# A change to a kernel

A Trainium2 kernel in raw Bass. Each change is traced through the code before it is run; then its result is given, and at the end why.

## The inputs

From the reference program:

~~~python
D_MODEL = 1024
BATCH = 1
SEQ = 512
DEPTH = 1
HEAD_DIM = 64
N_ATTN_HEADS = 8
ATTN_WIDTH = N_ATTN_HEADS * HEAD_DIM
N_SGU_GROUPS = 8
SGU_GROUP_DIM = 64
SGU_WIDTH = N_SGU_GROUPS * SGU_GROUP_DIM
MIX_WIDTH = ATTN_WIDTH + SGU_WIDTH
IN_WIDTH = 3 * ATTN_WIDTH + 2 * SGU_WIDTH
DILATION_PATTERNS = ((128, 1), (512, 4), (2048, 16))
SGU_CHUNK = 128
ROPE_THETA = 500000.0
ROT_DIM = HEAD_DIM // 4
N_GROUPS = 4
EXPERTS_PER_GROUP = 8
TOP_K = 2
EXPERT_FF = 256
LN_EPS = 1e-5
NEG_INF = -1e30
DEEPNORM_ALPHA = (2 * DEPTH) ** 0.25
DEEPNORM_BETA = (8 * DEPTH) ** -0.25
DEPTH_2 = 2
GRID_W = 64
CTX_LEN = 256
N_EVEN = (DEPTH_2 + 1) // 2
N_ODD = DEPTH_2 // 2
EPS = 1e-6
ROPE_BASE = 10000.0
CHUNK = 128
Q_BLOCK = 128
RET_HEADS = 8
RET_DK = 64
RET_DV = 64
RET_WIDTH = RET_HEADS * RET_DV
SSD_HEADS = 8
SSD_HEADDIM = 64
SSD_INNER = SSD_HEADS * SSD_HEADDIM
SSD_GROUPS = 2
SSD_STATE = 128
SSD_CONV = 5
CONV_CH = SSD_INNER + 2 * SSD_GROUPS * SSD_STATE
MLA_HEADS = 16
def setup_inputs(seed=0):
    out = dict(first_inputs(seed))
    for name, value in second_inputs(seed + 1).items():
        if name != "x":
            out[name + "_2"] = value
    return out
def setup_inputs(seed=0):
    import zlib
    import numpy as np
    out = dict(_drawn_inputs(seed))
    spreads = {}
    factors = {'sgu_ln_b': 7.937,
     'b_group': 8.0,
     'b_expert': 8.0,
     'ssd_conv_b_2': 6.224,
     'ssd_d_2': 8.0,
     'ssd_norm_w_2': 8.0,
     'ret_gn_w_2': 8.0,
     'mla_q_norm_w_2': 8.0,
     'mla_kv_norm_w_2': 8.0,
     'final_norm_w_2': 2.79}
    for name, (base, spread) in spreads.items():
        noise = np.random.default_rng([zlib.crc32(name.encode()), seed]).standard_normal(out[name].shape)
        drawn = base * np.exp(spread * noise) if base else spread * noise
        out[name] = jnp.asarray(drawn.astype(out[name].dtype))
    for name, factor in factors.items():
        out[name] = (out[name] * factor).astype(out[name].dtype)
    return out
~~~

## The kernel

This version passes the check below. Parts that the changes do not touch are left out, as marked.

~~~python
import numpy as np
import concourse.bass as bass
from concourse import mybir
P = 128
F32 = mybir.dt.float32
F32R = mybir.dt.float32r
I32 = mybir.dt.int32
U32 = mybir.dt.uint32
NTILE = 16
ALU = mybir.AluOpType
ACT = mybir.ActivationFunctionType
AX = mybir.AxisListType.X
# ... lines 13 to 15 left out
EPS1, EPS2 = 1e-5, 1e-6
# ... lines 17 to 47 left out
FOLLOWS = dict(
    score2=("score", 32), o2=("o", 4), p2_T=("prob_T", 32), qk6_T=("qk_T", 8), k_nope=("qk6_T", 12), kv_s=("kv_r", 6),
    y_s=("y_r", 6), sc_s=("raw_r", 6), outp0=("out1", 8), outp1=("outp0", 12), gu0=("up", 32),
    gu1=("gu0", 88), down0=("down", 32), down1=("down0", 72), mixed_T=("mix_T", 4), conv_in=("gproj", 12), zproj=("conv_in", 16),
# ... lines 52 to 71 left out
    pT_dve=("masked", 32), q_pe_low=("conv", 8), h2=("h1", 4), result=("h2", 4), combined=("logit", 4), selected=("chosen", 1),
    token_ids=("selected", 1), conv_w=("wsp_m", 1), log_a=("conv_w", 1), cums_used=("log_a", 1), neg_cum=("cums_used", 1))
class Lane:
    def __init__(self, e, own):
        self.e, self.own, self.passed, self.raised, self.tally, self.last = e, own, {}, {}, {}, None
    def wait_ge(self, sig, value):
        if value > 0 and sig.base + value > self.passed.get(sig.sem.name, 0):
            self.e.wait_ge(sig.sem, sig.base + value)
            self.passed[sig.sem.name] = sig.base + value
    def settle(self):
        if self.last:
            self.wait_ge(*self.last)
    def up(self, ins, sig):
        sig = sig or self.own
        assert sig.before is None or self.raised[sig.before[0]] == sig.before[1]
        n = self.raised[sig.name] = self.raised.get(sig.name, 0) + 1
        self.last = (sig, n)
        return ins.then_inc(sig.sem, 1)
    def tt(self, dst, a, b, op, inc=None):
        return self.up(self.e.tensor_tensor(dst, a, b, op), inc)
    def ts(self, dst, a, s1, s2, op0, op1=None, inc=None):
        if op1 is None:
            return self.up(self.e.tensor_scalar(dst, a, s1, None, op0), inc)
        return self.up(self.e.tensor_scalar(dst, a, s1, s2, op0, op1), inc)
    def stt(self, dst, a, s, b, op0, op1, inc=None):
        return self.up(self.e.scalar_tensor_tensor(dst, a, s, b, op0, op1), inc)
    def red(self, dst, a, op, neg=False, inc=None):
        return self.up(self.e.tensor_reduce(dst, a, AX, op, negate=neg), inc)
    def recip(self, dst, a, inc=None):
        return self.up(self.e.reciprocal(dst, a), inc)
    def copy(self, dst, src, inc=None):
        return self.up(self.e.tensor_copy(dst, src), inc)
    def fn(self, dst, src, f, inc=None, **kw):
        return self.up(self.e.activation(dst, src, f, **kw), inc)
    def cast(self, dst, src, inc=None):
        return self.up(self.e.copy(dst, src), inc)
    def mul(self, dst, src, by, inc=None):
        return self.up(self.e.mul(dst, src, by), inc)
    def acc(self, out, pairs, inc=None):
# ... lines 111 to 114 left out
    def each(self, outs, inc=None):
# ... lines 116 to 123 left out
class Chain:
    def __init__(self, lane):
        self.lane = lane
    def tt(self, *a, **k):
        self.lane.settle()
        return self.lane.tt(*a, **k)
    def ts(self, *a, **k):
        self.lane.settle()
        return self.lane.ts(*a, **k)
    def stt(self, *a, **k):
        self.lane.settle()
        return self.lane.stt(*a, **k)
# ... lines 136 to 148 left out
    def __init__(self, name, sem, base, before=None):
        self.name, self.sem, self.base, self.before = name, sem, base, before
# ... lines 151 to 171 left out
def program(nc, A, out):
    S = Sems(nc, FOLLOWS)
# ... lines 174 to 181 left out
    gate, sm = at("gate", 7792, 2048), at("sm", 9840, 292)
# ... lines 183 to 204 left out
    hl = H[:, 0:4096].rearrange("p (t d) -> p t d", t=4)
    ht = H[:, :].rearrange("p (t d) -> p t d", t=6)
    ss = sm[:, 280:292]
# ... lines 208 to 268 left out
    def ffn_pieces(l):
# ... lines 270 to 273 left out
        for g in range(11):
            st.append(("gate", [g]))
            if g > 1 and g % 2:
                st.append(("down", [g - 2, g - 1]))
            elif g == 1:
                st.append(("down", [0]))
            st.append(("up", [g]))
        st.append(("down", [9, 10]))
        for what, gs in st:
            STEPS[l].append((what, gs, len(U)))
            if what == "down":
# ... lines 285 to 287 left out
            for g in gs:
                hi = wHP[l][(len(U) - FFN[l]) % 3]
                if what == "down":
                    piece(A["w_ffn_down_2"][l][256 * g:256 * g + 256, :], (S(f"down{l}"), n_dn), hi)
# ... lines 292 to 313 left out
    for n, u in enumerate(U):
        u["slot"], u["turn"] = n % 4, 16 * (n // 4 + 1)
        u["raw"] = ring[:, 2048 * (n % 4):2048 * (n % 4) + u["k"] * u["n"]]
        if u["hi"] is not None:
# ... lines 318 to 333 left out
    def landed(x, n):
        x.wait_ge(S(f"piece{U[n]['slot']}"), U[n]["turn"])
        return cut(U[n], U[n]["raw"])
    def high(a, n, *after):
        u = U[n]
        landed(a, n)
        if u["hi_free"]:
            a.wait_ge(*u["hi_free"])
        for x in after:
            a.wait_ge(*x)
        a.cast(u["hi"], u["raw"], inc=S("high"))
    def low(v, n):
        u = U[n]
        v.wait_ge(S("high"), u["ord"])
        v.tt(u["low"], u["raw"], u["hi"].bitcast(F32), ALU.subtract, inc=S("low"))
    def high_part(a, n, q):
        u, s_ = U[n], slice(512 * q, 512 * q + 512)
        landed(a, n)
        a.cast(u["hi"][:, s_], u["raw"][:, s_], inc=S("high") if q == 3 else None)
    def low_part(g, n, q):
        u, s_ = U[n], slice(512 * q, 512 * q + 512)
        g.wait_ge(S("high"), u["ord"])
        g.tt(u["low"][:, s_], u["raw"][:, s_], u["hi"][:, s_].bitcast(F32), ALU.subtract, inc=S("low_p") if q == 3 else None)
    def parts(p, n):
        p.wait_ge(S("low_p" if U[n]["pool"] else "low"), U[n]["low_ord"])
        return cut(U[n], U[n]["hi"]), cut(U[n], U[n]["low"])
    def ask(v):
        v.wait_ge(S("val"), v.raised[S("arg").name])
    def answer(a, dst, src, f, **kw):
        a.wait_ge(S("arg"), a.raised.get(S("val").name, 0) + 1)
        a.fn(dst, src, f, inc=S("val"), **kw)
    def count(x, name):
        return x.raised.get(S(name).name, 0)
    def rope(v, x, heads, width, r0, half, cs, sn, u, w, inc):
        xr = x.rearrange("p (h d) -> p h d", d=width)[:, :, r0:r0 + 2 * half].rearrange("p h (a f) -> p h a f", a=2)
        uu = u[:, 0:heads * 2 * half].rearrange("p (h a f) -> p h a f", a=2, f=half)
        ww = w[:, 0:heads * 2 * half].rearrange("p (h a f) -> p h a f", a=2, f=half)
        shape = [P, heads, 2, half]
        v.settle()
        v.tt(uu, xr, cs.unsqueeze(1).unsqueeze(1).to_broadcast(shape), ALU.mult)
        v.tt(ww, xr, sn.unsqueeze(1).unsqueeze(1).to_broadcast(shape), ALU.mult)
# ... lines 375 to 394 stand in the diff
    early = [[gate[:, :], AT[:, 4096:6144]], [R[:, 8192:10240], MIX[:, 0:2048]]]
    def ada_fetch(s, c):
        s.wait_ge(S("ada_row"), c - 1)
        for r in range(2):
            s.e.dma_start(early[c % 2][r].rearrange("p (k n) -> p k n", k=4),
                          A["w_ada_2"][c // 12][512 * r:512 * r + 512, 512 * (c % 12):512 * (c % 12) + 512].rearrange("(k p) n -> p k n", p=P)).then_inc(
                S(f"ada_w{c % 2}").sem, 16)
    def ada_weights(p, c):
        if c < 16:
            p.wait_ge(S(f"ada_w{c % 2}"), 32 * (c // 2 + 1))
            return [x.rearrange("p (k n) -> p k n", k=4) for x in early[c % 2]]
        return [landed(p, ADA[c - 16] + r) for r in range(2)]
    arow, sel24 = H[:, 4224:4736], H[:, 5168:5200]
    cTv = H[:, 4736:5168].rearrange("p (k s) -> p k s", k=8)
    ada_bank = lambda l: 5 - l
    def ada_pe(p, c):
        if c < 24:
            w, b, q = ada_weights(p, c), ada_bank(c // 12), c % 12
            p.wait_ge(S("bcol"), 1)
            for i in range(2):
                for j in range(4):
                    k = 2 * j + i
                    ins = p.e.matmul(PS[32 * j:32 * j + 32, 512 * b:512 * b + 512], cTv[:, k, 22 - 2 * q:54 - 2 * q], w[k // 4][:, k % 4, :],
                                     start=q == 0 and i == 0, stop=q == 11 and i == 1)
            p.up(ins, S("ada_row"))
        if c in (12, 24):
            p.wait_ge(S("ada_copy"), c // 12)
            p.each([(bk(ada_bank(c // 12 - 1), 24, 24 * b), arow[:, 128 * b:128 * b + 128], sel24[:, 0:24]) for b in range(4)], S("ada_T"))
    def ada_act(a, c):
        if c in (11, 23):
            a.wait_ge(S("ada_row"), c + 1)
            a.wait_ge(S("ada_T"), c // 12)
            a.cast(arow, bk(ada_bank(c // 12)), inc=S("ada_copy"))
    def ada_dve(v, c):
        if c in (12, 24):
            l = c // 12 - 1
            cut4 = lambda x: x.rearrange("p (c b) -> p c b", b=4)
            v.wait_ge(S("ada_T"), l + 1)
            for b in range(4):
                v.tt(adav[l].rearrange("p (c b) s -> p c b s", b=4)[:, :, b, :], bk(ada_bank(l), 24, 24 * b).rearrange("p (c s) -> p c s", s=2),
                     cut4(bcol[:, 48 * l:48 * l + 48])[:, :, b].unsqueeze(2).to_broadcast([P, 12, 2]), ALU.add)
# ... lines 436 to 438 left out
    dl, dlw, dz, sA, sB, CU, ET = (sm[:, 66 + 16 * j:82 + 16 * j] for j in range(7))
    la, WW, la2, ET2 = sm[:, 192:208], sm[:, 208:224], sm[:, 264:272], sm[:, 272:280]
# ... lines 441 to 451 left out
    def begin_sp(s):
        def tile(j):
            s.e.dma_start(hl[:, j, :], A["x"][0][128 * j:128 * j + 128, :]).then_inc(S(f"x_in{j}").sem, 16)
# ... lines 455 to 463 left out
    def begin_pe(p):
        p.wait_ge(S("ident"), 16)
        for q in range(8):
# ... lines 467 to 473 left out
            p.turns([(bk((q + 1) % 8, 128, 128 * k), hl[:, j, 128 * (4 * b + k):128 * (4 * b + k) + 128]) for k in range(4)], ident, S("x_T"))
# ... lines 475 to 480 left out
        a.fn(cond, cond, ACT.Silu, inc=S("cond"))
# ... lines 482 to 487 left out
    def begin_dve(v):
        v.up(v.e.memset(H[:, 4736:5168], 0.0), None)
        for q in range(8):
# ... lines 491 to 501 left out
            v.tt(xL[:, 4 * b:4 * b + 4, ts_], bk((q + 1) % 8).rearrange("p (k t) -> p k t", k=4), xH[:, 4 * b:4 * b + 4, ts_].bitcast(F32),
                 ALU.subtract, inc=S("x_low"))
# ... lines 504 to 512 left out
    def angles_dve(v):
# ... lines 514 to 525 left out
        c.ts(kk, kk, magic, None, ALU.subtract)
        c.stt(rr, kk, -c1, ang, ALU.mult, ALU.add)
        c.stt(rr, kk, -c2, rr, ALU.mult, ALU.add)
        c.stt(rr, kk, -c3, rr, ALU.mult, ALU.add)
# ... lines 530 to 543 left out
    LNS1 = X[:, 448:464]
# ... lines 545 to 604 left out
    def proj1_act(a):
        for n in range(10):
# ... lines 607 to 613 left out
            for t in range(4):
# ... lines 615 to 630 left out
                else:
                    a.fn(vst[:, t, :], bk(t), ACT.Gelu, inc=S("act1"))
                    ln_act(a, LNS1)
# ... lines 634 to 637 left out
    def proj1_dve(v):
# ... lines 639 to 645 left out
        for n in range(10):
# ... lines 647 to 655 left out
            for t in range(4):
# ... lines 657 to 665 left out
                elif n == 9:
                    v.wait_ge(S("act1"), 13 + t)
                    ln_dve(v, vst[:, t, :], 512, rows[:, 0:512], rows[:, 512:1024], EPS1, LNS1, S("vs_norm"))
# ... lines 669 to 682 left out
    ml = lambda n: (sm[:, 2 * (n % 8):2 * (n % 8) + 1], sm[:, 2 * (n % 8) + 1:2 * (n % 8) + 2])
    ADA_AT = [n for n in range(35) if n % 8 in (4, 6)]
    ml1 = lambda n: (sm[:, 2 * (n % 16):2 * (n % 16) + 1], sm[:, 2 * (n % 16) + 1:2 * (n % 16) + 2])
    l8 = [sm[:, 16 * j:16 * j + 16].rearrange("p (n c) -> p n c", c=2)[:, :, 1] for j in range(2)]
    inv8 = [sm[:, 32 + 8 * j:40 + 8 * j] for j in range(2)]
# ... lines 688 to 702 left out
    def m_low(v, k):
        v.wait_ge(S("m_high"), k + 1)
        v.tt(mL[:, k, :], mT[:, k, :], mH[k].bitcast(F32), ALU.subtract, inc=S("m_low"))
# ... lines 706 to 789 left out
    lnr = X[:, 1024:5120]
# ... lines 791 to 794 left out
    def out1_sp(s):
# ... lines 796 to 798 left out
        for j, nm in enumerate(("ln1_g", "ln1_b")):
            s.e.dma_start(lnr[:, 1024 * j:1024 * j + 1024], row(A[nm][0], 1024)).then_inc(S("in3").sem, 16)
# ... lines 801 to 805 left out
    def out1_pe(p):
# ... lines 807 to 811 left out
        def turn(t):
            p.wait_ge(S("h1"), t + 1)
            for b in range(2):
                p.wait_ge(S("h1_T_copy"), 2 * t + b - 1)
                p.turns([(bk(5 + b, 128, 128 * j), hl[:, t, 128 * (4 * b + j):128 * (4 * b + j) + 128]) for j in range(4)],
# ... lines 817 to 852 left out
        turn(3)
        keep_busy(p, 7, 3)
        logits(3)
        keep_busy(p, 7, 22)
    def out1_act(a):
        high(a, W_O)
        m_high(a, 3)
        high(a, W_O + 1)
        for k in range(4):
            a.wait_ge(S("mix_T"), k + 1)
            a.cast(mH[4 + k], bk(MIXB[k]), inc=S("mix_T_copy"))
        high(a, W_O + 2)
        high(a, W_O + 3)
        def copies(t):
            for b in range(2):
                a.wait_ge(S("h1_T"), 2 * t + b + 1)
                a.cast(hT[:, 4 * b:4 * b + 4, 128 * t:128 * t + 128], bk(5 + b).rearrange("p (k t) -> p k t", k=4), inc=S("h1_T_copy"))
        a.wait_ge(S("gate_T"), 1)
        a.cast(grow, PS[0:16, 512 * 7:512 * 8], inc=S("gate_copy"))
        for t in range(4):
            if t:
                copies(t - 1)
            ln_act(a, LNS1)
        copies(3)
    def out1_dve(v):
        def logit(t):
            v.wait_ge(S("logit_m"), t + 1)
            v.tt(lg[:, t, :], bk(3 + t % 2, 36), br, ALU.add, inc=S("logit"))
        low(v, W_O)
        m_low(v, 3)
        ada_dve(v, 24)
        low(v, W_O + 1)
        for k in range(4):
            v.wait_ge(S("mix_T_copy"), k + 1)
            v.tt(mL[:, 4 + k, :], bk(MIXB[k]), mH[4 + k].bitcast(F32), ALU.subtract, inc=S("m_low"))
        v.wait_ge(S("in3"), 144)
        for c in range(2):
            for t in range(4):
                g = 4 * c + t
                if g in (1, 2):
                    low(v, W_O + 1 + g)
# ... lines 894 to 901 stand in the diff
        logit(3)
    GATES = [(l, m) for l in range(2) for m in (2, 5)]
    grow = H[0:16, 4224:4736]
    def gates_kept(g):
        g.wait_ge(S("gate_copy"), 1)
        for j, lm in enumerate(GATES):
            for s_ in range(2):
                g.e.dma_start(gd[lm][s_, :].rearrange("(k p) -> k p", p=P),
                              grow[s_:16:2, 128 * j:128 * j + 128]).then_inc(S("gate_kept").sem, 16)
    def gates_rows(g, l, m, n):
        g.wait_ge(S("gate_kept"), 128)
        for s_ in range(n):
            g.e.dma_start(gv[l][m][:, s_, :], row(gd[l, m][s_, :], D)).then_inc(S(f"gate{l}{m}").sem, 16)
    def out1_pool(g):
        gates_kept(g)
        for t in range(4):
            g.wait_ge(S("h1"), t + 1)
            g.e.dma_start(h1d[128 * t:128 * t + 128, :], hl[:, t, :]).then_inc(S("h1_kept").sem, 16)
    wgu_all = A["w_gate_up"][0].rearrange("g e (p k) n -> (g e) p k n", p=P)
    wd_all = A["w_down"][0].rearrange("g e (p k) n -> (g e) p k n", p=P)
    eji = sm[:, 0:64].bitcast(I32)
    idx = sm[:, 224:256].bitcast(U32)
    tidx, didx = idx[:, 0:16], idx[:, 16:32]
    rt0 = X[:, 5264:6144]
    gm, ge, oh, ky, km, ps = (rt0[:, 16 * j:16 * j + 16] for j in range(6))
    w1c, w2c, dd = km[:, 8:12], km[:, 12:16], gm[:, 12:16]
    A1, A2, AS = (MIX[:, 128 * j:128 * j + 128] for j in range(3))
    AS5 = MIX[:, 256:416]
    v32 = lambda a: a.rearrange("p (t n) -> p t n", t=4)
    at_row = MIX[:, 960:1984].rearrange("p (n i) -> p n i", n=8)
    of_tile = rt0[:, 448:704].rearrange("p (n j c) -> p n j c", n=8, j=2)
    sel = [(MIX[:, 960 + 128 * n:1088 + 128 * n], rt0[:, 448 + 32 * n:480 + 32 * n]) for n in range(8)]
    def route_pe(p):
        p.wait_ge(S("chosen"), 1)
        tile = lambda q, n: v32(AS)[:, q, :].unsqueeze(1).to_broadcast([P, n, 32])
        p.e.matmul(bk(0, 160), C["U"], AS5, start=True, stop=False)
        for q in range(4):
            ins = p.e.matmul(bk(0, 160).rearrange("p (t n) -> p t n", t=5)[:, q + 1:5, :], ones, tile(q, 4 - q),
                             start=False, stop=q == 3)
        p.up(ins, S("ranks"))
        keep_busy(p, 7, 38)
        p.wait_ge(S("selected"), 1)
        p.acc(bk(1, 32), sel, inc=S("row_ids"))
# ... lines 945 to 948 left out
    def route_dve(v):
# ... lines 950 to 975 left out
        c.stt(e2, o1, -3e38, es, ALU.mult, ALU.add)
# ... lines 977 to 982 left out
        c.tt(AS, A1, A2, ALU.add, inc=S("chosen"))
# ... lines 984 to 990 left out
        for j in range(4):
            c.ts(less[:, 4 * j:4 * j + 4], C["tid"], 4096.0 - (S_ if j == 3 else 0.0), None, ALU.subtract)
# ... lines 993 to 995 left out
        c.ts(spill, bk(0, 32, 128), 48.5, 1.0 / 32, ALU.subtract, ALU.mult)
        v.ts(free, bk(0, 32, 128), 32.5, None, ALU.is_lt)
        c.ts(spill, spill, magic, None, ALU.add)
        c.ts(spill, spill, magic, 0.0, ALU.subtract, ALU.max)
# ... lines 1000 to 1003 left out
        incl, before, taken = pad[1][:, 0, 16:48], pad[1][:, 0, 15:47], pad[1][:, 1, 16:48]
        c.stt(RV, before, 64.0, C["hh"], ALU.mult, ALU.add)
# ... lines 1006 to 1017 left out
        c.ts(x012, x012, magic, None, ALU.subtract)
        c.stt(sub, x1, -16.0, x2, ALU.mult, ALU.add)
        v.stt(h8, x0, -64.0, x1, ALU.mult, ALU.add)
        v.stt(pc, x2, -32.0, code, ALU.mult, ALU.add)
# ... lines 1022 to 1028 left out
        c.stt(hot, freecode.unsqueeze(1).to_broadcast([P, 8, 32]), 1.0, bc(k1, 32), ALU.add, ALU.is_equal)
        v.tt(h8, h8, sp, ALU.subtract)
# ... lines 1031 to 1033 left out
        c.stt(pos, h8, 32.0, pc, ALU.mult, ALU.add)
        c.ts(jc, pos, 1.0 / 128, -0.498, ALU.mult, ALU.add)
        c.ts(jc, jc, magic, None, ALU.add)
        c.ts(jc, jc, magic, None, ALU.subtract)
        c.stt(pc, jc, -128.0, pos, ALU.mult, ALU.add)
# ... lines 1039 to 1047 left out
        v.ts(idx, bk(1, 32), 4096.0, None, ALU.add, inc=S("token_ids"))
        c.red(ejf, cmpv, ALU.add)
        c.ts(is_, ejf, 31.5, None, ALU.is_lt)
        c.stt(is_, freecode, 0.5, is_, ALU.is_gt, ALU.mult)
# ... lines 1052 to 1054 left out
        c.tt(v4(ge), gl, b4(gm[:, 0:4], 4), ALU.subtract, inc=S("arg"))
        ask(v)
        c.red(ps[:, 0:4], v4(ge), ALU.add)
        c.recip(ps[:, 0:4], ps[:, 0:4])
        c.tt(dd, m2, m1, ALU.subtract, inc=S("arg"))
        ask(v)
        c.ts(w1c, dd, 1.0, None, ALU.add)
        c.recip(w1c, w1c)
        c.tt(w1c, w1c, ps[:, 0:4], ALU.mult)
        c.tt(w2c, w1c, dd, ALU.mult)
    hg = [MIX[:, 4096:5120], MIX[:, 5120:6144], X[:, 0:1024]]
    yo = [MIX[:, 2048:3072], MIX[:, 3072:4096]]
    sil, ab, abT = ([MIX[:, a_ + 256 * j:a_ + 256 * j + 256] for j in range(2)] for a_ in (0, 512, 1024))
    aT = AT[:, :].rearrange("p (k t) -> p k t", k=8)
    tiles8 = lambda z: z[:, :].rearrange("p (t k i) -> p t k i", t=6, k=8)
    aTt, aLt, aHt = tiles8(AT), tiles8(ATr), tiles8(H_r)
    hgT = [aTt[:, j] for j in range(2)]
    hnb0 = [aTt[:, 2 + j] for j in range(2)]
    hnb6 = [R[:, 0:1024]] + 3 * [R[:, 1024:2048]]
    TAIL_OF = {4: 1, 5: 2, 0: 3, 1: 4, 2: 5, 3: 6}
    def a_high(a, t):
        a.wait_ge(S("tail_dve"), 4 * TAIL_OF[t])
        a.wait_ge(S("tail_act"), 4 * TAIL_OF[t])
        if t < 4:
            a.wait_ge(S(f"h2_kept{t}"), 16)
        a.cast(aHt[:, t], aTt[:, t], inc=S("a_high"))
    def a_low(v, t):
        v.wait_ge(S("a_high"), TAIL_OF[t])
        v.tt(aLt[:, t], aTt[:, t], aHt[:, t].bitcast(F32), ALU.subtract, inc=S("a_low"))
    NG = 8
    SLOTS = [(Z[:, a_:a_ + 2048], (S(w_), n)) for Z, a_, w_, n in (
        (ring, 0, "out1", 8), (R, 6144, "o", 4), (R, 2048, "out1", 8), (HIw, 0, "out1", 4), (HIw, 2048, "out1", 4),
        (X, 3072, "masked", 32), (X, 1024, "h1", 4), (gate, 0, "out1", 8), (ring, 2048, "out1", 8), (ring, 4096, "out1", 4),
        (ring, 6144, "out1", 4), (R, 8192, "spatial", 4), (R, 0, "out1", 8), (R, 10240, "out1", 8), (R, 4096, "o", 4))]
    ONCE = {9: (AT[:, 4096:6144], (S("o_copy"), 4)), 10: (H[:, 4096:6144], (S("gate_kept"), 128)), 11: (AT[:, 2048:4096], (S("out1"), 8))}
    NS = len(SLOTS)
    AHEAD = NS + len(ONCE)
    FIRST = [14, 5, 1, 17, 9, 3, 4, 12, 13, 10, 0, 2, 7, 8, 11, 15, 16, 6]
    turn_of = lambda m: m if m < 9 else m - len(ONCE)
    before = lambda m: m - AHEAD if m < AHEAD + 9 else m - NS
    slot_of = lambda m: ONCE[m] if m in ONCE else SLOTS[turn_of(m) % NS]
    def expert_slot(g, third, c):
        return slot_of(12 * g + 4 * third + c)[0].rearrange("p (k n) -> p k n", k=2 if third == 2 else 4)
# ... lines 1098 to 1106 stand in the diff
        return S(f"w_spill{third}"), 64 * (g + 1)
    def expert_piece(s, m):
        g, third, c = m // 12, m % 12 // 4, m % 4
        if m in FIRST:
            s.wait_ge(*slot_of(m)[1])
        else:
            s.wait_ge(*own_done(before(m) // 12, before(m) % 12 // 4))
        s.e.dma_start(expert_slot(g, third, c), expert_rows(third, 4 * g + c)).then_inc(S(f"w_home{third}{g % 2}").sem, 16)
    def experts_sp(s):
        for m in range(AHEAD, 12 * NG):
            expert_piece(s, m)
        s.wait_ge(*own_done(6, 2))
        for b in range(2):
            s.e.dma_start(w_v[b].rearrange("p (k n) -> p k n", k=4), W0[512 * b:512 * b + 512, 1024:1536].rearrange("(k p) n -> p k n", p=P)).then_inc(S(f"w_v{b}").sem, 16)
        for j, nm in enumerate(("ln2_g", "ln2_b")):
            s.e.dma_start(lnr[:, 2048 + 1024 * j:3072 + 1024 * j], row(A[nm][0], 1024)).then_inc(S("in4").sem, 16)
        fetch(s, WQK, own_done(7, 0))
        fetch(s, WQK + 3, own_done(7, 0))
        fetch(s, WQK + 1, own_done(7, 1))
    def experts_pool(g):
        g.wait_ge(S("logit"), 4)
        for x in hg:
            g.up(g.e.memset(x, 0.0), None)
        g.wait_ge(S("token_ids"), 1)
        g.settle()
        g.wait_ge(S("h1_kept"), 64)
        for j in range(NTILE + 5):
            if j < NTILE:
                n = j
                g.wait_ge(S("rows_T"), 2 * (j - 2))
                g.e.indirect_dma_start(hg[j % 3], None, h1d, bass.IndirectOffsetOnAxis(tidx[:, n:n + 1], 0),
                                       bounds_check=S_ - 1, oob_is_err=False).then_inc(S(f"rows{j % 3}").sem, 16)
            if j == 4:
                g.wait_ge(S("ada_add"), 2)
                g.wait_ge(S("gate_kept"), 128)
                g.wait_ge(*own_done(0, 2))
                g.e.dma_start(ht[:, 4:6, :], A["ctx_2"][0].rearrange("(t p) d -> p t d", p=P)).then_inc(S("ctx").sem, 16)
            if j >= 5:
                q = n = j - 5
                g.wait_ge(S("y_copy0"), q + 1)
                g.wait_ge(S("y_copy1"), q + 1)
                g.e.indirect_dma_start(yd, bass.IndirectOffsetOnAxis(didx[:, n:n + 1], 0), yo[q % 2], None,
                                       bounds_check=2 * S_ - 1, oob_is_err=False).then_inc(S(f"y_kept{q % 2}").sem, 16)
    def experts_pe(p):
# ... lines 1151 to 1156 left out
                        ident, S("rows_T"))
        def up(j, third):
            g, b = j // 2, 2 + j % 2
            p.wait_ge(*(spill_ready if j % 2 else home_ready)(g, third))
            for k in range(4):
                for c in range(4):
                    ins = p.e.matmul(PS[32 * c:32 * c + 32, 512 * b:512 * b + 512], hgT[j % 2][:, 4 * third + k, 32 * c:32 * c + 32],
                                     expert_slot(g, third, c)[:, k, :], start=third == 0 and k == 0, stop=third == 1 and k == 3)
            p.up(ins, S("up"))
        def down(j):
            g = j // 2
            p.wait_ge(S("hid_T_copy"), j + 1)
            p.wait_ge(*(spill_ready if j % 2 else home_ready)(g, 2))
            for h in range(2):
                p.wait_ge(S(f"y_copy{h}"), j)
                for f in range(2):
                    for c in range(4):
                        ins = p.e.matmul(PS[32 * c:32 * c + 32, 512 * (5 + h):512 * (6 + h)], abT[j % 2][:, 128 * f + 32 * c:128 * f + 32 * c + 32],
                                         expert_slot(g, 2, c)[:, f, 512 * h:512 * h + 512], start=f == 0, stop=f == 1)
                p.up(ins, S("down"))
        def hidden(j):
            p.wait_ge(S("hidden"), j + 1)
            p.wait_ge(S("hid_T_copy"), j)
            p.turns([(bk(4, 128, 128 * f), ab[j % 2].rearrange("p (i f) -> p f i", f=2)[:, f, :]) for f in range(2)], ident, S("hid_T"))
        def tail_half(q):
            p.wait_ge(S("normed"), q // 2 + 1)
            p.wait_ge(S("tail_dve"), 4 * ((q + 1) // 2))
            p.wait_ge(S("tail_act"), 4 * (q // 2))
            p.turns([(bk(7, 128, 128 * i), blk(hnb0[q // 2], 4 * (q % 2) + i)) for i in range(4)], ident, S("normed_T"))
        p.wait_ge(S("ada_add"), 2)
        rows(0)
        for g in range(NG):
            keep_busy(p, 2, 0 if g else 5)
            p.wait_ge(S("rowsA"), 2 * g + 1)
            p.wait_ge(S("rowsD"), 2 * g + 1)
            p.wait_ge(S("hidden"), 2 * g - 1)
            keep_busy(p, 2, 5 if g else 0)
            up(2 * g, 0)
            if g:
                hidden(2 * g - 1)
                down(2 * g - 1)
# ... lines 1198 to 1208 stand in the diff
                tail_half(g - 3)
            if g in (0, NG - 1):
                up(2 * g + 1, 1)
            hidden(2 * g)
            p.wait_ge(S("y_copy0"), 2 * g)
            keep_busy(p, 5, 5 if g else 0)
            down(2 * g)
            if g not in (0, NG - 1):
                up(2 * g + 1, 1)
            if g + 1 < NG:
                rows(2 * g + 3)
        hidden(2 * NG - 1)
        down(2 * NG - 1)
    def experts_act(a):
        def scaled():
            a.wait_ge(S("h1_kept"), 64)
            for t in range(4):
# ... lines 1226 to 1235 stand in the diff
            a.wait_ge(S("down"), 2 * j + 2)
            a.wait_ge(S(f"y_kept{j % 2}"), 16 * (j // 2))
            a.cast(yo[j % 2][:, 512:1024], bk(6), inc=S("y_copy1"))
        def spill_ids(g):
            if g == 0:
                a.wait_ge(S("expert_ids"), 1)
            return [(a.e.value_load(eji[0:1, 4 * g + c:4 * g + c + 1], min_val=0, max_val=31),
                     a.e.value_load(eji[0:1, 32 + 4 * g + c:33 + 4 * g + c], min_val=0, max_val=1)) for c in range(4)]
        def spill(g, third):
            a.wait_ge(*first_done(g, third))
            for c, (e, is_) in enumerate(ids):
                w = wd_all[bass.ds(e, 1)] if third == 2 else wgu_all[bass.ds(e, 1)][:, :, 4 * third:4 * third + 4, :]
                a.e.dma_start(expert_slot(g, third, c), w.rearrange("o p k n -> (o p) k n"), cond=is_).then_inc(S(f"w_spill{third}").sem, 16)
        a.fn(sm[:, 64:65], ones[:, 0:1], ACT.Silu)
        rows(0)
        ids = spill_ids(0)
        rows(1)
        for g in range(NG):
            spill(g, 0)
            if g:
                y(2 * g - 1)
            silu(2 * g)
            spill(g, 1)
            if g + 1 < NG:
                rows(2 * g + 2)
            if g in (0, NG - 1):
                silu(2 * g + 1)
            if g == NG - 1:
                wv_high(a, 0)
            y(2 * g)
            spill(g, 2)
            if g not in (0, NG - 1):
                silu(2 * g + 1)
            if g == 1:
                scaled()
            if g + 1 < NG:
                rows(2 * g + 3)
                ids = spill_ids(g + 1)
            if g == 2:
                a.wait_ge(S("ctx"), 16)
                for t in (4, 5):
                    head_act(a, t, hnb0[t % 2])
            if g in (4, 6):
                t = 2 + g // 2
                tail_act(a, 7, aTt[:, t], 0, 0, 1, t)
                a_high(a, t)
        wv_high(a, 1)
        y(2 * NG - 1)
# ... lines 1284 to 1290 stand in the diff
            v.wait_ge(S("hid_T"), j - 1)
            v.tt(ab[j % 2], sil[j % 2], bk(2 + j % 2, 256, 256), ALU.mult, inc=S("hidden"))
        def turned(j):
            v.wait_ge(S("hid_T"), j + 1)
            v.wait_ge(S("down"), 2 * (j - 1))
            v.copy(abT[j % 2], bk(4, 256), inc=S("hid_T_copy"))
        def y(j):
            v.wait_ge(S("down"), 2 * j + 1)
            v.wait_ge(S(f"y_kept{j % 2}"), 16 * (j // 2))
            v.copy(yo[j % 2][:, 0:512], bk(5), inc=S("y_copy0"))
        rows(0)
        rows(1)
        for g in range(NG):
            if g:
                turned(2 * g - 1)
                y(2 * g - 1)
            hidden(2 * g)
            if g + 1 < NG:
                rows(2 * g + 2)
            turned(2 * g)
            if g in (0, NG - 1):
                hidden(2 * g + 1)
            y(2 * g)
            if g not in (0, NG - 1):
                hidden(2 * g + 1)
            if g + 1 < NG:
                rows(2 * g + 3)
            if g == 2:
                for t in (4, 5):
                    head_dve(v, t, hnb0[t % 2])
            if g in (3, 5):
                t = 4 + g // 5
                tail_dve(v, 7, aTt[:, t], 0, 0, 1, t)
            if g == 5:
                a_low(v, 4)
            if g == 7:
                a_low(v, 5)
        wv_low(v, 0)
        turned(2 * NG - 1)
        y(2 * NG - 1)
    def like(x, y):
# ... lines 1332 to 1393 left out
    def wv_low(v, b):
        v.wait_ge(S("wv_high"), b + 1)
        v.tt(wv_l[b], w_v[b], wv_h[b].bitcast(F32), ALU.subtract, inc=S("wv_low"))
# ... lines 1397 to 1473 left out
    def qkv_act(a):
# ... lines 1475 to 1492 left out
        def keep(t):
            a.wait_ge(S("h2"), t + 1)
            a.e.dma_start(hd[128 * t:128 * t + 128, :], hl[:, t, :]).then_inc(S(f"h2_kept{t}").sem, 16)
# ... lines 1496 to 1503 left out
        a.wait_ge(S("down"), 2 * NTILE)
# ... lines 1505 to 1528 left out
        copy(8)
        ln_act(a, LNS2)
        tail(2)
        keep(3)
        copy(9)
        copy(10)
        tail(3)
        cut_act(a)
        copy(11)
        turned(7)
        copy(12)
        decays_act(a)
        copy(13)
        turned(9)
        copy(14)
        turned(11)
        copy(15)
        turned(13)
        copy(16)
        turned(14)
        for b, (t0, ln) in ((6, (0, 512)), (7, (512, 256))):
            a.wait_ge(S("dt_raw"), b - 5)
            a.cast(dts[:, t0:t0 + ln], bk(b, ln), inc=S("dt_copy"))
        copy(17)
        for i in (15, 16, 17):
            turned(i)
    def qkv_dve(v):
        g2, b2 = lnr[:, 2048:3072], lnr[:, 3072:4096]
        stat, mv, rs = LNS2[:, 0:12], LNS2[:, 12:14], LNS2[:, 14:15]
        c = Chain(v)
        def combine(t):
            x, (ca, cb) = hl[:, t, :], cmb[2 * (t % 2):2 * (t % 2) + 2]
            v.wait_ge(S("scaled"), 4)
            v.wait_ge(S(f"gathered{t}"), 32)
            c.stt(x, ca, w1c[:, t:t + 1], x, ALU.mult, ALU.add)
            c.stt(x, cb, w2c[:, t:t + 1], x, ALU.mult, ALU.add, inc=S("combined"))
            v.settle()
            for j in range(2):
                v.up(v.e.bn_stats(stat[:, 6 * j:6 * j + 6], x[:, 512 * j:512 * j + 512]), None)
            v.settle()
            v.up(v.e.bn_aggr(mv, stat), None)
# ... lines 1570 to 1581 stand in the diff
            tail_dve(v, 6, aTt[:, t], 0, 0, 1, t)
        wv_low(v, 1)
        for n in range(4):
            low(v, WQK + n)
        for t in range(4):
            combine(t)
            if t:
                tail(t - 1)
            norm(t)
            if t:
                a_low(v, t - 1)
            head_dve(v, t, hnb6[t])
        m8 = sm[:, 256:264]
        def middle(t):
            v.wait_ge(S("proj6_copy"), G6.index(("v", t)) + 1)
            v.settle()
            v.red(m8, vh(rv[:, t, :]), ALU.add)
            v.settle()
            v.stt(vh(rv[:, t, :]), bc(m8, 64), -1.0 / 64, vh(rv[:, t, :]), ALU.mult, ALU.add, inc=S("v_mid"))
        steps_dve(v)
        roped(v, G6.index(("q", 0)))
        tail(3)
        roped(v, G6.index(("q", 1)))
        a_low(v, 3)
        v.red(sel32, ident.rearrange("p (j n) -> p n j", n=32), ALU.add, inc=S("sel32"))
        middle(4)
        middle(5)
        roped(v, G6.index(("q", 2)))
        middle(0)
        roped(v, G6.index(("q", 3)))
        middle(3)
        v.wait_ge(S("cut"), 2)
        v.tt(Dr, Dr, E2, ALU.mult)
        middle(1)
        middle(2)
        for t in KV[2:]:
            roped(v, G6.index(("k", t)))
        v.wait_ge(S("conv_w_T"), 1)
        v.tt(dt, bk(6, 96).rearrange("p (t n) -> p t n", t=6), dtb.unsqueeze(1).to_broadcast([P, 6, 16]), ALU.add)
        v.copy(X[:, 4256:4304], bk(6, 48, 256), inc=S("conv_w"))
    def roped(v, i):
# ... lines 1623 to 1636 left out
    sel32 = sm[:, 224:256]
# ... lines 1638 to 1641 left out
    def qkv_sp(s):
        fetch(s, WQK + 2, (S("down"), 2 * NTILE))
    def qkv_pool(g):
        for t in range(4):
            if t == 0:
                g.wait_ge(S("y_kept0"), 16 * 8)
                g.wait_ge(S("y_kept1"), 16 * 8)
                g.wait_ge(S("down"), 2 * NTILE)
# ... lines 1650 to 1655 left out
        g.wait_ge(S("h2"), 4)
# ... lines 1657 to 1690 left out
    later, sooner, left = X[:, 4472:4600], X[:, 6016:6144], sm[:, 64:192]
    dt = X[:, 4344:4440].rearrange("p (t n) -> p t n", t=6)
    fl = lambda a: a.rearrange("p t n -> p (t n)")
    def softplus_dve(v, x, n, u, w, lw, z):
        c = Chain(v)
        c.ts(u, x, -1.0, None, ALU.mult)
        c.tt(u, x, u, ALU.min, inc=S("arg"))
        ask(v)
        c.ts(w, u, 1.0, None, ALU.add, inc=S("arg"))
        ask(v)
        c.ts(w, w, 1.0, None, ALU.subtract)
# ... lines 1702 to 1712 left out
    def decay_dve(v):
# ... lines 1714 to 1720 left out
        c.tt(WW, ET, CU, ALU.subtract)
        for j in range(2):
            rs = slice(64 * j, 64 * j + 64)
            c.copy(la2[rs, :], la[rs, :].rearrange("p (n j) -> p n j", j=2)[:, :, j])
        c.ts(ET2, la2, 128.0, None, ALU.mult, inc=S("arg"))
# ... lines 1726 to 1730 left out
        a.fn(ET2, ET2, ACT.Exp, inc=S("val"))
# ... lines 1732 to 1765 left out
    def ret_pe(p):
# ... lines 1767 to 1782 left out
        def raw(i):
# ... lines 1784 to 1787 left out
            for g in range(4):
                for j in range(2):
                    rs = slice(64 * j, 64 * j + 64)
                    ins = p.e.matmul(bk(RAW_AT[j], 128, 128 * g), rkT[rs, t, g, :], rqT[rs, t, g, :],
# ... lines 1792 to 1828 left out
    def ret_act(a):
# ... lines 1830 to 1833 left out
        def expand(a_, b_):
            for s_ in range(a_, b_):
# ... lines 1836 to 1838 left out
                for j in range(2):
                    rs = slice(64 * j, 64 * j + 64)
                    a.cast(blocks(e, n)[rs, :].rearrange("p (g j d) -> p g j d", g=4, j=2)[:, :, j, :], state(e, n)[rs, :, :],
# ... lines 1842 to 1969 left out
    def conv_act(a):
        a.wait_ge(S("params"), 144)
        a.fn(ea, alog, ACT.Exp, inc=S("exp_a"))
        softplus_act(a, X[:, 5632:5728], X[:, 5728:5824], sm[:, 32:128])
# ... lines 1974 to 2010 left out
    def conv_dve(v):
        v.wait_ge(S("exp_a"), 1)
        c = Chain(v)
        softplus_dve(v, fl(dt), 96, X[:, 5632:5728], X[:, 5728:5824], sm[:, 32:128], sm[:, 128:224])
        c.tt(lad, dt, ea.unsqueeze(1).to_broadcast([P, 6, 16]), ALU.mult)
        c.ts(fl(lad), fl(lad), -1.0, None, ALU.mult, inc=S("log_a"))
        for b in range(8):
            if b % 2 == 0:
                low(v, RET + 3 + b // 2)
            if b == 2:
# ... lines 2021 to 2025 left out
                c.tt(fl(ws), fl(to_), fl(cu), ALU.subtract, inc=S("arg"))
# ... lines 2027 to 2030 left out
            for t0, ln, at_ in SEG:
                dst = cv[b % 2][:, t0:t0 + ln]
                c.ts(dst, raw[b % 2][:, at_ - 2:at_ - 2 + ln], cwc[:, b, 0:1], None, ALU.mult)
                for tap in range(1, 5):
                    c.stt(dst, raw[b % 2][:, at_ - 2 + tap:at_ - 2 + tap + ln], cwc[:, b, tap:tap + 1], dst, ALU.mult, ALU.add,
# ... lines 2036 to 2070 left out
    def mix_rest(v, i):
# ... lines 2072 to 2074 left out
        v.tt(oLm[:, k, ts_], bk(MIX_BANK(i), (512, 256)[j]), oHm[k][:, ts_].bitcast(F32), ALU.subtract, inc=S("mix_low"))
    def mix_split(v, k, ts_):
        v.wait_ge(S("mix_high"), k + 1)
        v.tt(oLm[:, k, ts_], aT[:, k, ts_], oHm[k][:, ts_].bitcast(F32), ALU.subtract, inc=S("mix_low"))
# ... lines 2079 to 2200 left out
    def ssd_dve(v):
# ... lines 2202 to 2205 left out
        def prep(i):
            t = ORDER[i]
            v.settle()
            for q in (2 * i, 2 * i + 1):
                v.wait_ge(S("shifted"), q + 1)
                v.wait_ge(S("cum_s"), q + 1)
                for j in range(4):
                    h = 4 * (q % 2) + j
                    x = cumF[i % 2][:, h, :]
                    v.stt(x, bk(4 + q % 2, 128, 128 * j), cu[:, t, 8 + h:9 + h], x, ALU.subtract, ALU.min,
# ... lines 2216 to 2285 left out
        v.tt(y, y, SZ[ON[m]], ALU.mult, inc=S("z_gated"))
# ... lines 2287 to 2343 left out
    def mix_dve(v):
# ... lines 2345 to 2351 left out
        for t in range(6):
            y = mx[:, t, 512:1024]
            v.stt(y, y, g8[:, t:t + 1], snw, ALU.mult, ALU.mult, inc=S("ssd_norm"))
# ... lines 2355 to 2361 left out
    def back_pool(g):
# ... lines 2363 to 2365 left out
        for t in range(4):
            g.wait_ge(S(f"h2_kept{t}"), 16)
            g.e.dma_start(hl[:, t, :], hd[128 * t:128 * t + 128, :]).then_inc(S("back").sem, 16)
# ... lines 2369 to 2378 left out
    def ffn_pe(p, l, oT_, first_w, end):
# ... lines 2380 to 2433 left out
        for m_, (what, gs, first) in enumerate(STEPS[l]):
            if m_ == 0:
                continue
            if what != "down":
# ... lines 2438 to 2451 left out
            else:
                ws = [parts(p, first + j) for j in range(len(gs))]
                last = m_ == len(STEPS[l]) - 1
                def down(n, n_dn, part, start, stop):
# ... lines 2456 to 2461 left out
                    if stop:
                        p.up(ins, S(f"down{l}"))
# ... lines 2464 to 2466 left out
                for n in range(n_ahead):
                    p.wait_ge(S(f"down_mul{l}"), n_dn + n - 2)
                    down(n, n_dn + n, (0,), True, False)
                p.wait_ge(S(f"ac_low{l}"), gs[-1] + 1)
                for n in range(2 * nt):
                    p.wait_ge(S(f"down_mul{l}"), n_dn - 2)
                    if n < n_ahead:
                        down(n, n_dn, (1,), False, True)
                    else:
                        down(n, n_dn, range(len(gs)), True, True)
# ... lines 2477 to 2479 left out
    def ffn_act(a, l, end):
# ... lines 2481 to 2501 left out
        for m_, (what, gs, first) in enumerate(STEPS[l]):
# ... lines 2503 to 2514 left out
            elif what == "up":
                g = gs[0]
                a.wait_ge(S(f"gu_mul{l}"), 2 * ns * (g + 1))
                if g >= 2:
                    a.wait_ge(S(f"down{l}"), DOWN_AT[l][g - 2])
# ... lines 2520 to 2523 left out
    def ffn_dve(v, l, end):
# ... lines 2525 to 2530 left out
        def norm(t):
            tail_dve(v, 6, xs[t % 2], l, 3, 4, t, (S(f"a_high{l}"), t - 1))
            v.wait_ge(S(f"a_high{l}"), t + 1)
            v.tt(aL_[:, :, 128 * t:128 * t + 128], xs[t % 2], aH_[:, :, 128 * t:128 * t + 128].bitcast(F32), ALU.subtract,
                 inc=S(f"a_low{l}"))
        for c in range(2):
            for t in range(nt):
                g = nt * c + t
                x = ADDX[l][g % 2]
                hv = ht[:, t, 512 * c:512 * c + 512]
# ... lines 2541 to 2548 left out
                v.tt(hv, hv, x, ALU.add, inc=S(f"res_add{l}"))
# ... lines 2550 to 2565 left out
        for m_, (what, gs, first) in enumerate(STEPS[l]):
# ... lines 2567 to 2571 left out
            if what == "up":
# ... lines 2573 to 2581 left out
                if g >= 2:
                    v.wait_ge(S(f"down{l}"), DOWN_AT[l][g - 2])
                v.settle()
                v.tt(acv[g % 2][1][:, :, 0:128 * nt], sv[:, :, 0:128 * nt], acv[g % 2][0][:, :, 0:128 * nt].bitcast(F32),
                     ALU.subtract, inc=S(f"ac_low{l}"))
            elif what == "down":
                for t in range(nt):
                    for c in range(2):
                        cc = slice(512 * c, 512 * c + 512)
                        x = TMPS[l][n_dn % 2]
                        v.wait_ge(S(f"down{l}"), n_dn + 1)
# ... lines 2593 to 2603 left out
    for l in range(2):
        n = 0
        for what, gs, first in STEPS[l]:
            if what == "down":
# ... lines 2608 to 2748 left out
    def latent_dve(v):
# ... lines 2750 to 2772 left out
        def low_q(t):
            ts_ = slice(128 * t, 128 * t + 128)
            for h, (k0, m) in enumerate(((0, 4), (4, 2))):
                v.wait_ge(S("cq_high"), 2 * t + h + 1)
                v.tt(cqL[:, k0:k0 + m, ts_], cqT[:, k0:k0 + m, ts_], cqHs[h][:, :, ts_].bitcast(F32), ALU.subtract, inc=S("cq_low"))
        def low_k(i):
            ts_ = slice(128 * CK[i], 128 * CK[i] + 128)
            v.wait_ge(S("ck_high"), i + 1)
            v.tt(ckL[:, :, ts_], ckT[:, :, ts_], ckH[:, :, ts_].bitcast(F32), ALU.subtract, inc=S("ck_low"))
# ... lines 2782 to 2810 left out
        v.tt(kx[:, :, 0, :], ku[:, :, 0, :], kw[:, :, 1, :], ALU.subtract)
# ... lines 2812 to 2868 left out
    def pe_low(g, hf, j):
        g.wait_ge(S("pe_high"), 3 * hf + j + 1)
        g.tt(peL[hf][j], quF[hf][j][:, :, 64:96], peH[j].bitcast(F32), ALU.subtract, inc=S("pe_low"))
# ... lines 2872 to 2875 left out
    def wq_low(g, hf, j):
        g.wait_ge(S("wq_high"), 3 * hf + j + 1)
        g.wait_ge(S("pe_low"), 3 * hf + j + 1)
        for x in (0, 8):
            g.settle()
            g.tt(nqL[hf][j][:, x:x + 8, :], quF[hf][j][:, x:x + 8, 0:64], nqH[j][:, x:x + 8, :].bitcast(F32), ALU.subtract,
# ... lines 2882 to 2886 left out
    def kn_low(g, hf):
        g.wait_ge(S("kv_high"), 3 * hf + 1)
        g.wait_ge(S("wq_low"), 3 * hf + 3)
        for k in range(2):
            g.tt(nkL[hf][k], kvF[hf][:, 8 * k:8 * k + 8, 0:64], nkH[:, 8 * k:8 * k + 8, :].bitcast(F32), ALU.subtract, inc=S("kv_low"))
# ... lines 2892 to 2895 left out
    def v_low(g, hf):
        for k in range(2):
            g.wait_ge(S("kv_high"), 3 * hf + 2 + k)
            g.tt(kvL[hf][:, 8 * k:8 * k + 8, 64:128], kvF[hf][:, 8 * k:8 * k + 8, 64:128], vH[k].bitcast(F32), ALU.subtract, inc=S("kv_low"))
# ... lines 2900 to 3111 left out
    def heads_dve(v):
        def q_split(g):
            for e in range(2):
                v.wait_ge(S("q_high"), 2 * g + e + 1)
                v.tt(q2(g, e, 1)[NOPE[e], :], bk(7)[NOPE[e], :], q2(g, e, 0)[NOPE[e], :].bitcast(F32), ALU.subtract, inc=S("q_low"))
        def k_split(g, *es):
            o_ = 3328 if g else 1024
            for e in es:
                v.wait_ge(S("k_high"), 2 * g + e + 1)
                v.tt(k2(g, e, 1)[NOPE[e], :], PS[NOPE[e], o_:o_ + 768], k2(g, e, 0)[NOPE[e], :].bitcast(F32), ALU.subtract, inc=S("k_low"))
        def q_pe_split(g, *es):
            for e in es:
                v.wait_ge(S("q_pe_high"), 2 * g + e + 1)
                v.tt(q2(g, e, 1)[PE_[e], :], bk(7 if g else 6)[PE_[e], :], q2(g, e, 0)[PE_[e], :].bitcast(F32), ALU.subtract, inc=S("q_pe_low"))
# ... lines 3126 to 3131 left out
        for e in range(2):
            k_split(0, e)
            v.wait_ge(S("k_pe_high"), e + 1)
            v.tt(k2(0, e, 1)[PE_[e], :], PS[PE_[e], 2048:2816], k2(0, e, 0)[PE_[e], :].bitcast(F32), ALU.subtract, inc=S("k_pe_low"))
# ... lines 3136 to 3166 left out
    def heads_pool(g):
# ... lines 3168 to 3178 left out
        def rest_of(*ks):
            for k in ks:
                g.wait_ge(S("o_high"), k + 1)
                g.tt(oL[:, k, :], oT[:, k, :], oH(k).bitcast(F32), ALU.subtract, inc=S("o_low"))
# ... lines 3183 to 3198 left out
    def last_dve(v, t):
        rstd_dve(v, t)
        v.wait_ge(S("final_w"), 16)
        v.stt(ht[:, t, :], ht[:, t, :], ss[:, 6 + t:7 + t], fw, ALU.mult, ALU.mult, inc=S("result"))
# ... lines 3203 to 3331 left out
~~~

## The check

Each version is built for the chip and then run in the instruction-level simulator with its race detector on. The run must end, and the outputs must be finite and agree with the reference within bounds. A version can fail by a data race, a semaphore race, a deadlock, NaN or inf, wrong values, a read of memory that it has not written, or a refusal by the build. The simulator fills memory that was never written with NaN and refuses most reads of bytes that still belong to an earlier tile.

## Change 1, to the kernel above

~~~diff
--- before.py
+++ after.py
@@ -375,20 +375,22 @@
         v.settle()
         v.tt(xr[:, :, 0, :], uu[:, :, 0, :], ww[:, :, 1, :], ALU.subtract)
         v.tt(xr[:, :, 1, :], uu[:, :, 1, :], ww[:, :, 0, :], ALU.add, inc=inc)
-    def ln_dve(v, x, n, g, b, eps, scratch, inc):
+    def ln_dve(v, x, n, g, b, eps, scratch, inc, stats=None):
         stat, mv, rs = scratch[:, 0:12], scratch[:, 12:14], scratch[:, 14:15]
         c = Chain(v)
         v.settle()
+        if stats is not None:
+            stat = stats
         for j in range(n // 512):
-            v.up(v.e.bn_stats(stat[:, 6 * j:6 * j + 6], x[:, 512 * j:512 * j + 512]), None)
+            if stats is None or j:
+                v.up(v.e.bn_stats(stat[:, 6 * j:6 * j + 6], x[:, 512 * j:512 * j + 512]), None)
         v.settle()
         v.up(v.e.bn_aggr(mv, stat[:, 0:6 * (n // 512)]), None)
         c.ts(rs, mv[:, 1:2], eps, None, ALU.add, inc=S("arg"))
+        c.stt(x, x, mv[:, 0:1], g, ALU.subtract, ALU.mult)
         ask(v)
         v.recip(rs, rs)
-        c.ts(x, x, mv[:, 0:1], rs, ALU.subtract, ALU.mult)
-        c.tt(x, x, g, ALU.mult)
-        c.tt(x, x, b, ALU.add, inc=inc)
+        c.stt(x, x, rs, b, ALU.mult, ALU.add, inc=inc)
     def ln_act(a, scratch):
         answer(a, scratch[:, 14:15], scratch[:, 14:15], ACT.Sqrt)
     bcol = H[:, 4096:4192]
@@ -894,8 +896,12 @@
                 hv = hl[:, t, 512 * c:512 * c + 512]
                 v.wait_ge(S("out1"), g + 1)
                 v.stt(hv, hv, ALPHA, bk(g % 3), ALU.mult, ALU.add, inc=S("added1"))
+                halves = sm[:, 12 * t:12 * t + 12]
                 if c:
-                    ln_dve(v, hl[:, t, :], 1024, lnr[:, 0:1024], lnr[:, 1024:2048], EPS1, LNS1, S("h1"))
+                    ln_dve(v, hl[:, t, :], 1024, lnr[:, 0:1024], lnr[:, 1024:2048], EPS1, LNS1, S("h1"), halves)
+                else:
+                    v.settle()
+                    v.up(v.e.bn_stats(halves[:, 0:6], hv), None)
                     if t >= 2:
                         logit(t - 2)
         logit(2)
@@ -1098,9 +1104,9 @@
     def expert_rows(third, e):
         return wd_all[e] if third == 2 else wgu_all[e][:, 4 * third:4 * third + 4, :]
     def own_done(g, third):
-        return (S("down"), 4 * g + 4) if third == 2 else (S("up"), 4 * g + 3 + third)
+        return (S("down"), 4 * g + 4) if third == 2 else (S("up"), 4 * g + 2 + 2 * third)
     def first_done(g, third):
-        return (S("down"), 4 * g + 2) if third == 2 else (S("up"), 4 * g + 1 + third)
+        return (S("down"), 4 * g + 2) if third == 2 else (S("up"), 4 * g + 1 + 2 * third)
     def home_ready(g, third):
         return S(f"w_home{third}{g % 2}"), 64 * (g // 2 + 1)
     def spill_ready(g, third):
@@ -1198,11 +1204,11 @@
             else:
                 rows(1)
             keep_busy(p, 3, 5 if g > 1 else 0)
-            up(2 * g, 1)
             p.wait_ge(S("rowsA"), 2 * g + 2)
             p.wait_ge(S("rowsD"), 2 * g + 2)
             p.wait_ge(S("hidden"), 2 * g)
             up(2 * g + 1, 0)
+            up(2 * g, 1)
             if g + 1 < NG:
                 rows(2 * g + 2)
             if 3 <= g < 7:
@@ -1226,10 +1232,10 @@
                 a.mul(hl[:, t, :], hl[:, t, :], ALPHA, inc=S("scaled"))
         def rows(j):
             a.wait_ge(S("rows_T"), 2 * j + 1)
-            a.wait_ge(S("up"), 2 * j - 2)
+            a.wait_ge(S("up"), 2 * j - 2 + (j + 1) % 2)
             a.cast(hgT[j % 2][:, 0:4, :], bk(0).rearrange("p (k t) -> p k t", k=4), inc=S("rowsA"))
         def silu(j):
-            a.wait_ge(S("up"), 2 * j + 2)
+            a.wait_ge(S("up"), 2 * j + 2 + (j + 1) % 2)
             a.wait_ge(S("hidden"), j - 1)
             a.fn(sil[j % 2], bk(2 + j % 2, 256), ACT.Silu, inc=S("silu"))
         def y(j):
@@ -1284,7 +1290,7 @@
     def experts_dve(v):
         def rows(j):
             v.wait_ge(S("rows_T"), 2 * j + 2)
-            v.wait_ge(S("up"), 2 * j - 2)
+            v.wait_ge(S("up"), 2 * j - 2 + (j + 1) % 2)
             v.copy(hgT[j % 2][:, 4:8, :], bk(1).rearrange("p (k t) -> p k t", k=4), inc=S("rowsD"))
         def hidden(j):
             v.wait_ge(S("silu"), j + 1)
@@ -1570,12 +1576,11 @@
             c.ts(rs, mv[:, 1:2], EPS1, None, ALU.add, inc=S("arg"))
         def norm(t):
             x = hl[:, t, :]
+            v.wait_ge(S("in4"), 32)
+            c.stt(x, x, mv[:, 0:1], g2, ALU.subtract, ALU.mult)
             ask(v)
             v.recip(rs, rs)
-            c.ts(x, x, mv[:, 0:1], rs, ALU.subtract, ALU.mult)
-            v.wait_ge(S("in4"), 32)
-            c.tt(x, x, g2, ALU.mult)
-            c.tt(x, x, b2, ALU.add, inc=S("h2"))
+            c.stt(x, x, rs, b2, ALU.mult, ALU.add, inc=S("h2"))
         def tail(t):
             if t == 2:
                 v.wait_ge(S("combined"), 4)
~~~

### Trace

1. The hunks, in order.
   - `ln_dve` gains `stats`. The normalisation becomes two `stt` calls: `(x-mean)*g` before `ask`, then `x*rs+b` after `recip`.
   - `out1_dve` adds `halves = sm[:, 12t:12t+12]`. It passes this to `ln_dve` and gains an `else:` holding `settle` and a `bn_stats`. The printed lines `if t >= 2: logit(t - 2)` follow it as context.
   - `own_done` and `first_done` get new `up` counts for third 0 and third 1.
   - `experts_pe` moves `up(2 * g, 1)` behind `up(2 * g + 1, 0)`.
   - `rows` and `silu` on ACT and `rows` on DVE change their `up` counts by `(j + 1) % 2`.
   - `norm` in `qkv_dve` gets the same two-`stt` form, with the `in4` wait moved up.

2. `ln_dve` arithmetic and order. The old form is ((x-m)*rs)*g+b and the new one is ((x-m)*g)*rs+b, which agree up to rounding. The `c.ts(rs, ...)` raises `arg` and becomes `last`, so the first `c.stt` settles on it and also sees `mv`. ACT takes the square root of `rs` while the `stt` touches only x, `mv[:, 0:1]` and g. Does the second `stt` see both x and `rs`? `recip` raises the lane's own signal after the first `stt` raised the same one. The settle on the later count therefore covers both. Closed.

3. Stats. `bn_stats` for j=0 is skipped only when `stats` is given, and `halves[:, 0:6]` is written at c=0 from `hv`, columns 0:512, after a settle on `added1`. At c=1 the j=1 call fills columns 6:12, and `bn_aggr` reads 12 columns after a settle. Does anyone else use `sm` 0:48 in between? `ml1`, `l8` and `inv8` are attention statistics. The out projection behind `out1` consumes the finished attention output, and `eji` belongs to routing afterwards. The proj1 caller passes no `stats` and keeps its scratch. No printed line writes these columns between c=0 and c=1.

4. `else:` and the lines under it. After the change the body reads:
   `if c:` / `ln_dve(..., halves)` / `else:` / `v.settle()` / `v.up(v.e.bn_stats(...))` / `if t >= 2:` / `logit(t - 2)`.
   The context line `if t >= 2:` stands at 20 spaces, the same column as `ln_dve(` and as the new `v.settle()`. Before the change it was the tail of the `if c:` body. With `else:` inserted above it, it is the tail of the `else` body. So `logit(0)` and `logit(1)` are now issued at c=0, t=2 and t=3, and none is issued inside the loop at c=1.

5. DVE stream by hand.
   - c=0, t=0 (g=0): wait `out1`>=1, `added1` 1, `bn_stats`.
   - t=1 (g=1): `low(W_O+2)`, wait `out1`>=2, `added1` 2, `bn_stats`.
   - t=2 (g=2): `low(W_O+3)`, wait `out1`>=3, `added1` 3, `bn_stats`, then `logit(0)`, which does `v.wait_ge(S("logit_m"), 1)`.
   - Everything after that waits behind it in the DVE queue, including t=3 and all of c=1.

6. Can `logit_m` reach 1 at that point? It counts the router logits that PE writes into bank `3 + t % 2`, read by `v.tt(lg[:, t, :], bk(3 + t % 2, 36), br, ...)`. The body of `logits` is left out, but its stationary data is the transposed hidden state. That comes from `turn(t)`, which starts with `p.wait_ge(S("h1"), t + 1)`, and from ACT `copies(t)`, which waits for `h1_T`. For tile 0, `turn(0)` needs `h1`>=1. `h1` is raised only as the `inc` of `ln_dve` at c=1, t=0, which is g=4. On DVE that instruction is behind the blocked wait.
   The ring is: DVE waits for `logit_m` 1, PE waits for `h1` 1, and `h1` 1 waits for DVE. ACT is held too, because `ln_act` for t=0 waits for an `arg` that DVE raises at g=4. In the old code `logit(0)` came at c=1, t=2, after `h1` had reached 3, so the ring was open.

7. Could some earlier increment meet the wait? `wait_ge` uses `sig.base + value`, and the signal's counts start above those of whatever it follows. The wait is skipped only if this lane has already passed that count, and value 1 is the first for `logit_m`. Could the builder's `up` assertion fire first? `logit` would need a predecessor signal unfinished at c=0, t=2 but finished at c=1, t=2. Of the signals raised on DVE there, `added1` stands at 7 of 8 and `h1` at 3 of 4 at the old place. Neither was complete, so neither can be that predecessor. The build has no visible cause to stop.

8. The expert reorder. The new `up` order in group g is (2g,0)=4g+1, (2g+1,0)=4g+2, (2g,1)=4g+3, (2g+1,1)=4g+4.
   - `own_done`: third 0 gives 4g+2 and third 1 gives 4g+4, both right. `first_done`: 4g+1 and 4g+3, both right.
   - `silu(2g)` waits for 2j+3=4g+3, and `silu(2g+1)` for 2j+2=4g+4.
   - `rows(j)` reuses `hgT[j % 2]` of j-2. Even j needs 2j-1, and the new count is 2j-2+1. Odd j needs 2j-2.
   - For g=0, 3 and 7 the waits before `up(2g+1,0)` name `rowsA`/`rowsD` 2g+2 and `hidden` 2g. ACT and DVE issue those earlier. `spill(g,0)` waits only for 4g+1. No ring here, and banks 2 and 3 stay separate.

9. `norm` in `qkv_dve`. The first `stt` settles on the `arg` raised with `mv`, the `in4` wait of 32 precedes the use of `g2`, and the second `stt` settles on `recip`. `b2` is covered by the same `in4` wait.

10. Weighing. The layer-norm algebra, the statistics columns and the `up` counts all hold. The `logit` calls captured by the new `else:` make DVE wait at c=0, t=2 for a product of `h1`, which DVE itself raises only at c=1. This is certain on every schedule and is met before routing and the experts. The forecast is a hang in out1.

Verdict before the run: it deadlocks (chance of passing: 3 in 100).

### Result

The version deadlocked.

~~~text
DeadlockException: Deadlock detected!
simulate(): machine quiescent with 64 timeline(s) still parked — deadlock:
  core 0 I-12902: parked on SemWait { wait: SyncWait { sync_type: semaphore, id: 221, ant_name: Some("s_arg"), wait_mode: sem_ge_imm, wait_value: Some(10), wait_reg: None }, receive_overhead_ns: 8 }
  core 0 I-1448: parked on SemWait { wait: SyncWait { sync_type: semaphore, id: 114, ant_name: Some("s_h1"), wait_mode: sem_ge_imm, wait_value: Some(1), wait_reg: None }, receive_overhead_ns: 29 }
[cut]
~~~

## Trying a fix

Step 6 found it. `s_h1` >= 1 is the wait of `turn(0)` or `out1_pool`; `s_arg` >= 10 is likely `ln_act` for tile 0. The cut message omits DVE's `logit_m` wait. The inserted `else:` captured `logit(t - 2)`, which belongs to c=1.

~~~diff
--- before.py
+++ after.py
@@ -903,6 +903,6 @@
                     v.settle()
                     v.up(v.e.bn_stats(halves[:, 0:6], hv), None)
-                    if t >= 2:
-                        logit(t - 2)
+                if c and t >= 2:
+                    logit(t - 2)
         logit(2)
         logit(3)
~~~

`logit(0)` and `logit(1)` return to c=1, after `h1` 3 and 4 are issued, so the ring opens, and `bn_stats` stays at c=0. No count changes. The risk is a fault the hang hid: left-out users of `sm` columns 0 to 47, or of the reordered `up` counts. The printed counts agree when recounted, so a pass is likely. Chance of passing: 87 in 100.

The patched version passed the check.

The run confirms that with `if c and t >= 2:` the program ends with outputs within bounds; the patched version was not run on a chip. The patch cures the fault: it removes the ring and adds no wait. It gives up no part of the change, since `bn_stats` stays at c=0. Giving `s_arg` to `ln_act` and the `s_h1` wait to `turn(0)` or `out1_pool` rests on printed waits, not on printed instruction numbers.

## Why change 1 failed

The rule comes from the code: an in-order stream must not wait for something that needs its own later instruction. Before the change, `if c:` kept each `logit(t - 2)` behind the `ln_dve` that its product needs. The Trainium skill's PSUM page calls the VectorE queue strict FIFO. The build finished, and the same ring would likely hang a chip too (not run).

The trace in hindsight. The forecast before the first run was right, by the real cause. Steps 4 to 6 decided it.

Step 1 is false in saying that both functions get new `up` counts for third 0 and third 1. `own_done` changes only for third 0, from 4g+3 to 4g+2, and `first_done` only for third 1, from 4g+2 to 4g+3. The counts that step 8 uses are right.

Step 9 is false for t=1 to 3 in "The first `stt` settles on the `arg` raised with `mv`". There `tail(t - 1)` stands between `combine(t)` and `norm(t)`, so the settle is on the last instruction of `tail_dve`, whose body is left out. `mv` was already ordered by the settle of `c.ts(rs, ...)`.

Steps 3 and 6 leaned on left-out lines, about `sm` 0:48 and `logits`. The patched version keeps both the early statistics and the expert reorder and passes, so it settles for the simulator the doubts in steps 2, 3, 8 and 9.

To carry over. When a change moves a wait earlier in an engine's stream, as an `else:` inserted before the tail of an `if` body can do by giving that tail to the other branch, check that the wait does not need, directly or through other engines, an instruction that the same engine issues later.
